# Transformer layer: windowed attention, gated MLP, feed-forward and per-layer gating

A Trainium2 kernel in Tile, and a series of changes to it. Each change is traced through the code, then its result is given.

Weights stream in blocks of eight 128×128 tiles through the three `st` slots; `split_block` turns each block into float32r high and low parts on ScalarE and VectorE, and `mm` adds three products per weight tile into a two-bank PSUM tile. Activations live in 74 slots of tag `s`, and single-bank PSUM tiles of tag `ax` serve the attention, the normalisation sums and the gated MLP. `wtile` walks `ORDER`; at each block after the first it loads the block three ahead and splits the block two ahead, and at every block it calls `tick`, which advances each background generator by one `yield`. Tile places the semaphore waits between engines and DMAs and hands a slot on when the last access of its former tile is done.

## The inputs

The reference program's inputs, by name, type and shape:

~~~text
x_prompt: float32 [1, 512, 2048]
x_sample: float32 [8, 1, 2048]
p_prompt: float32 [1, 1, 512, 256]
p_sample: float32 [1, 8, 1, 256]
state_attn_k: float32 [1, 8, 128, 4, 64]
state_attn_v: float32 [1, 8, 128, 4, 64]
state_conv: float32 [1, 8, 2, 11264]
attn_norm_w: float32 [1, 2048]
w_in: float32 [1, 2048, 3584]
q_norm_w: float32 [1, 64]
k_norm_w: float32 [1, 64]
attn_sinks: float32 [1, 16]
sgu_norm_w: float32 [1, 1024]
sgu_w: float32 [1, 4, 128, 128]
sgu_b: float32 [1, 4, 128]
w_br_attn: float32 [1, 1024, 2048]
w_br_gm: float32 [1, 1024, 2048]
w_gate: float32 [1, 2048, 4096]
b_gate: float32 [1, 4096]
w_out: float32 [1, 2048, 2048]
ffn_norm_w: float32 [1, 2048]
w_up: float32 [1, 2048, 11264]
conv_w: float32 [1, 3, 11264]
conv_b: float32 [1, 11264]
w_down: float32 [1, 5632, 2048]
ple_norm_w: float32 [1, 2048]
w_ple_gate: float32 [1, 2048, 2048]
w_ple_proj: float32 [1, 256, 2048]
~~~

## The kernel

This version passes the check below. Parts that the changes do not touch are left out, as marked.

~~~python
from contextlib import ExitStack
import numpy as np
import concourse.bass as bass
import concourse.tile as tile
from concourse import mybir
F32 = mybir.dt.float32
F32R = mybir.dt.float32r
AF = mybir.ActivationFunctionType
ALU = mybir.AluOpType
D = 2048
KD = D // 128
S = 512
NS = 8
NT = S + NS
HW = NT // 2
HP = S // 2
HS = NS // 2
NH = 16
HD = 64
NKV = 4
W = 128
GW = D // 2
KG = GW // 128
NG = 4
FF = (11 * D) // 4
KF = FF // 128
PD = 256
KP = PD // 128
EPS = 1e-6
SLOT = 538
NSLOT = 74
BLK = 8
N_IN = 28
K_TILES = (8, 9)
V_TILES = (10, 11)
Q_TILES = tuple(range(8))
GU_TILES = tuple(range(12, 20))
GV_TILES = tuple(range(20, 28))
MIX_TILES = (Q_TILES[0],) + sum(((Q_TILES[i + 1], GV_TILES[i]) for i in range(7)), ()) + GV_TILES[7:] + GU_TILES
FF_CHUNKS = (7, 7, 6, 6, 6, 6, 6)
SLOPES = np.exp2(-8.0 * np.arange(1, NH + 1, dtype=np.float32) / np.float32(NH)).astype(np.float32)
def ff_chunks():
    out, a = [], 0
    for n in FF_CHUNKS:
        out.append(list(range(a, a + n)))
        a += n
    return out
def paired(name, n0, n1, nk):
    seq = []
    for k in range(nk - 2):
        seq += [(name, k, n0), (name, k, n1)]
    return seq + [(name, k, n) for n in (n0, n1) for k in (nk - 2, nk - 1)]
def weight_order():
    o = []
    def nt(name, n, ks):
        o.extend((name, k, n) for k in ks)
# ... lines 57 to 68 left out
    for c in range(len(ch)):
        for i, j in enumerate(ch[c]):
            nt("up", j, range(KD))
            nt("up", KF + j, range(KD))
            if i == 0 and c > 0:
                for n in range(KD):
                    nt("down", n, ch[c - 1])
# ... lines 76 to 82 left out
ORDER = weight_order()
NB = len(ORDER) // BLK
assert NB * BLK == len(ORDER)
CV = {}
_c = 0
# ... lines 88 to 91 left out
NCV = _c
class Kernel:
    def __init__(self, ctx, tc, a):
# ... lines 95 to 99 left out
        self.stp = ctx.enter_context(tc.tile_pool(name="stp", bufs=3))
        self.sp = ctx.enter_context(tc.tile_pool(name="sp", bufs=NSLOT))
        self.cp = ctx.enter_context(tc.tile_pool(name="cp", bufs=1))
        self.smp = ctx.enter_context(tc.tile_pool(name="smp", bufs=2))
        self.mmp = ctx.enter_context(tc.tile_pool(name="mmp", bufs=2, space=bass.MemoryType.PSUM))
        self.axp = ctx.enter_context(tc.tile_pool(name="axp", bufs=4, space=bass.MemoryType.PSUM))
        self.pos = 0
        self.st = {}
        self.hi = {}
# ... lines 109 to 111 left out
    def nm(self, s):
        self.uid += 1
        return f"{s}_{self.uid}"
    def slot(self, dt=F32, name="s"):
        return self.sp.tile([128, SLOT], dt, tag="s", name=self.nm(name))
    def small(self, w, tag=None, p=128):
        return self.smp.tile([128, w], F32, tag=tag or f"w{w}", name=self.nm("sm"))
    def aux(self, name="ax"):
        return self.axp.tile([128, 512], F32, tag="ax", name=self.nm(name))
    def mmps(self):
        return self.mmp.tile([128, 2, 512], F32, tag="mm", name=self.nm("mm"))
    @staticmethod
    def v2(t, p0=0, p1=128):
        return t[p0:p1, 0:NT].rearrange("p (h w) -> p h w", h=2)
    @staticmethod
    def pv(ps):
        return ps[:, :, 0:HW]
    @staticmethod
    def cols(t, c, p0=0, p1=128):
        o = (c // 2) * HW + (c % 2) * 128
        return t[p0:p1, o:o + 128]
    def col(self, name, i=0, p0=0, p1=128):
        o, _ = CV[name]
        return self.cv[p0:p1, o + i:o + i + 1]
    def load_block(self, b):
        if b >= NB:
            return
        t = self.stp.tile([128, BLK * 128], F32, tag="st", name=f"st{b}")
        self.nc.sync.dma_start(t, self.a["w"][b])
        self.st[b] = t
    def split_block(self, b, part=(0, BLK)):
        if b >= NB:
            return
        t = self.st[b]
        if part[0] == 0:
            self.hi[b] = self.stp.tile([128, BLK * 128], F32R, tag="hi", name=f"hi{b}")
            self.lo[b] = self.stp.tile([128, BLK * 128], F32R, tag="lo", name=f"lo{b}")
        c = slice(part[0] * 128, part[1] * 128)
        hi, lo = self.hi[b], self.lo[b]
        self.nc.scalar.copy(hi[:, c], t[:, c])
        self.nc.vector.tensor_sub(lo[:, c], t[:, c], hi[:, c].bitcast(F32))
        if part[1] == BLK:
            del self.st[b]
    def block_start(self, b):
        if b > 0:
            self.load_block(b + 3)
            self.split_block(b + 2)
        self.tick()
    def tick(self):
        for g in list(self.bg):
            try:
                next(g)
            except StopIteration:
                self.bg.remove(g)
    def drain(self, g):
        if g in self.bg:
            for _ in g:
                pass
            self.bg.remove(g)
    def wtile(self, key):
        assert ORDER[self.pos] == key, (self.pos, ORDER[self.pos], key)
        b, j = divmod(self.pos, BLK)
        if j == 0:
            self.hi.pop(b - 1, None)
            self.lo.pop(b - 1, None)
            self.block_start(b)
        self.pos += 1
        s = slice(j * 128, (j + 1) * 128)
        return self.hi[b][:, s], self.lo[b][:, s]
    def mm(self, ps, key, x, start, stop):
        whi, wlo = self.wtile(key)
        xh, xl = self.v2(x[0]), self.v2(x[1])
        mm = self.nc.tensor.matmul
        for h in range(2):
            mm(ps[:, h, 0:HW], lhsT=whi, rhs=xh[:, h, :], start=start, stop=False)
        for h in range(2):
            mm(ps[:, h, 0:HW], lhsT=whi, rhs=xl[:, h, :], start=False, stop=False)
        for h in range(2):
            mm(ps[:, h, 0:HW], lhsT=wlo, rhs=xh[:, h, :], start=False, stop=stop)
    def ntile(self, name, n, ks, xs):
        ps = self.mmps()
        ks = list(ks)
        for i, k in enumerate(ks):
            self.mm(ps, (name, k, n), xs[k], i == 0, i == len(ks) - 1)
        return ps
    def split(self, src_v, name, scale=None):
        nc = self.nc
        hi, lo = self.slot(F32R, name + "h"), self.slot(F32R, name + "l")
        if scale is None:
            nc.scalar.copy(self.v2(hi), src_v)
            nc.vector.tensor_sub(self.v2(lo), src_v, self.v2(hi).bitcast(F32))
        else:
            nc.scalar.activation(self.v2(hi), src_v, AF.Copy, scale=scale)
            nc.vector.scalar_tensor_tensor(out=self.v2(lo), in0=src_v, scalar=scale, in1=self.v2(hi).bitcast(F32),
                                           op0=ALU.mult, op1=ALU.subtract)
        return hi, lo
    def rsqrt_rows(self, pss, out, factor, quick=False):
# ... lines 209 to 211 left out
        for h in range(2):
            nc.vector.tensor_scalar(out=v[:, h * HW:(h + 1) * HW], in0=pss[h], scalar1=factor, scalar2=EPS,
                                    op0=ALU.mult, op1=ALU.add)
        nc.vector.reciprocal(y[:, 0:HW], v[:, 0:HW])
        yield from slow
        nc.vector.reciprocal(y[:, HW:NT], v[:, HW:NT])
        yield from slow
        nc.scalar.activation(y[:, 0:NT], y[:, 0:NT], AF.Sqrt)
# ... lines 220 to 224 left out
    def ss_matmul(self, acc):
        pss = []
        for h in range(2):
            p = self.aux("ss")
            self.nc.tensor.matmul(p[:, 0:HW], lhsT=self.ones, rhs=acc[:, h * HW:(h + 1) * HW], start=True, stop=True)
            pss.append(p[:, 0:HW])
        return pss
    def norm_chain(self, acc, out):
        yield
        pss = self.ss_matmul(acc)
        yield from self.rsqrt_rows(pss, out, 1.0 / D, quick=True)
    def add_square(self, acc, src, first):
        nc = self.nc
        if first:
            nc.scalar.activation(acc[:, 0:NT], src[:, 0:NT], AF.Square)
        else:
            t = self.slot(name="sq")
            nc.scalar.activation(t[:, 0:NT], src[:, 0:NT], AF.Square)
            nc.vector.tensor_add(acc[:, 0:NT], acc[:, 0:NT], t[:, 0:NT])
    def run(self):
        nc, a = self.nc, self.a
        cp = self.cp
        self.ident = cp.tile([128, 128], F32, name="ident")
        self.ones = cp.tile([128, 128], F32, name="ones")
        self.cv = cp.tile([128, NCV], F32, name="cvt")
        nc.vector.memset(self.ones, 1.0)
        self.mhalf = cp.tile([128, 64], F32, name="mhalf")
        nc.scalar.activation(self.mhalf, self.ones[:, 0:64], AF.Copy, scale=-0.5)
        x = [self.slot(name="x") for _ in range(KD)]
        na = CV["an"][1]
        def load_x(*ks):
            for k in ks:
                nc.sync.dma_start(x[k][:, 0:NT], a["x"][k])
        t = self.stp.tile([128, BLK * 128], F32, tag="st", name="st0")
        self.st[0] = t
        def load_w0(i, j):
            nc.sync.dma_start(t[:, i * 128:j * 128], a["w"][0][:, i * 128:j * 128])
        load_x(0)
        nc.sync.dma_start(self.cv[:, 0:na], a["cv"][:, 0:na])
        load_w0(0, 2)
        load_x(1)
        load_w0(2, 4)
        load_x(2)
        load_w0(4, BLK)
        load_x(3)
        self.load_block(1)
        load_x(4, 5, 6, 7)
        self.load_block(2)
        load_x(*range(8, 12))
        def late_loads():
            self.load_block(3)
            load_x(*range(12, KD))
            nc.sync.dma_start(self.cv[:, na:], a["cv"][:, na:])
            nc.sync.dma_start(self.ident, a["ident"])
        self.late_loads = late_loads
        with ExitStack() as c2:
            self.atp = c2.enter_context(self.tc.tile_pool(name="atp", bufs=1, reuse_waits="tile"))
            self.front(x)
        with ExitStack() as c2:
            self.gmp = c2.enter_context(self.tc.tile_pool(name="gmp", bufs=1, reuse_waits="tile"))
            self.gates()
        self.w_out()
        with ExitStack() as c2:
            self.ffp = c2.enter_context(self.tc.tile_pool(name="ffp", bufs=1, reuse_waits="tile"))
            self.ffn()
        self.ple()
        assert self.pos == len(ORDER)
    def front(self, x):
        nc, a = self.nc, self.a
        atp = self.atp
        xn = []
        self.R = self.slot(name="R1")
        ps = [self.mmps(), self.mmps()]
        def xsplit(*ks):
            xn.extend(self.split(self.v2(x[k]), "xn", scale=self.col("an", k)) for k in ks)
        xsplit(0)
        self.split_block(0, (0, 2))
        xsplit(1)
        self.split_block(0, (2, 4))
        xsplit(2)
        self.split_block(0, (4, BLK))
        self.late_loads()
        self.dist = atp.tile([128, 256], F32, name="dist")
        nc.sync.dma_start(self.dist, a["dist"])
        self.halfm = atp.tile([128, 128], F32, name="halfm")
        nc.sync.dma_start(self.halfm, a["halfm"])
        xsplit(3)
        self.split_block(1)
        xsplit(*range(4, 8))
        self.split_block(2)
        xsplit(*range(8, 12))
        for key in paired("in", K_TILES[0], K_TILES[1], KD):
            k = key[1]
            w = 0 if key[2] == K_TILES[0] else 1
            self.mm(ps[w], key, xn[k], k == 0, k == KD - 1)
            if self.pos == BLK + 1:
                xsplit(*range(12, KD))
            if w == 0 and k == KD - 1:
                kr = [self.slot(name="k0")]
                nc.scalar.copy(self.v2(kr[0]), self.pv(ps[0]))
        kr.append(self.slot(name="k1"))
        nc.scalar.copy(self.v2(kr[1]), self.pv(ps[1]))
        self.xn = xn
        self.kr = kr
        self.rsq = [None] * 8
        self.qt = [None] * 8
        self.vt = [None] * 2
        self.zt = {}
        self.qs = atp.tile([128, 8, NS], F32, name="qs")
        self.attn_done = False
        self.norm_done = self.samp_done = False
        self.kp = []
# ... lines 337 to 345 left out
        self.kns = self.atp.tile([128, 2, NS], F32, name="kns")
        self.vns = self.atp.tile([128, 2, NS], F32, name="vns")
# ... lines 348 to 351 left out
        for n in MIX_TILES:
# ... lines 353 to 361 left out
            if self.attn_done:
                nc.scalar.activation(z[:, 0:NT], z[:, 0:NT], AF.Gelu_apprx_tanh)
                self.zt[n] = (z, True)
            else:
                self.zt[n] = (z, False)
# ... lines 367 to 400 left out
    def norm1(self, x):
# ... lines 402 to 413 left out
        self.rtok = self.atp.tile([128, 4], F32, name="rtok")
        nc.gpsimd.tensor_tensor(out=self.rtok, in0=rt, in1=self.mhalf[:, 0:4], op=ALU.pow)
        self.r2tok = self.atp.tile([128, 4], F32, name="r2tok")
        nc.vector.tensor_mul(self.r2tok, self.rtok, self.rtok)
        self.r8tok = self.atp.tile([128, 4], F32, name="r8tok")
# ... lines 419 to 442 left out
    def q_scale(self, j, sq):
# ... lines 444 to 459 left out
        rs = self.atp.tile([128, 8], F32, tag="rsq", bufs=8, name=self.nm("rsq"))
# ... lines 461 to 537 left out
    def head_bias(self, j, par):
        t, i4 = divmod(j, 4)
        h = (2 * t + par) * 4 + i4
        bh = self.atp.tile([128, 256], F32, tag="bh", bufs=3, name=self.nm("bh"))
        self.nc.gpsimd.tensor_scalar(out=bh, in0=self.dist, scalar1=float(SLOPES[h]), scalar2=None, op0=ALU.mult)
        self.bh[j, par] = bh
# ... lines 544 to 551 left out
        def keys(kt, c):
            if c == 0:
                return kt[:, 0:128]
            if c == 1:
                return kt[:, 0:256]
            if c == 2:
                return kt[:, 128:128 + 2 * 132].rearrange("p (a b) -> p a b", a=2)[:, :, 0:128]
            return kt[:, HW:HW + 256]
# ... lines 560 to 618 left out
    def head_pv(self, d):
        nc = self.nc
        j, par, t = d["j"], d["par"], d["t"]
        r0, r1 = par * 64, par * 64 + 64
        po = self.aux("po")
        vv = self.vv[2 * t + par]
        for kb in range(4):
            ph, pl = d["pt"][kb // 2]
            o = (kb % 2) * 256
            w = 256 if kb < 3 else 128
            for n, pp in enumerate((ph, pl)):
                nc.tensor.matmul(po[:, kb * 128:kb * 128 + w], lhsT=vv[:, kb * 128:(kb + 1) * 128], rhs=pp[:, o:o + w],
                                 start=kb == 0 and n == 0, stop=kb == 3 and n == 1, skip_group_check=True)
        if self.at[j] is None:
            self.at[j] = (self.slot(F32R, "ah"), self.slot(F32R, "al"))
# ... lines 634 to 643 left out
    def attn_sample(self):
        nc, a, atp = self.nc, self.a, self.atp
        while len(self.kp) < 4:
            yield
        def t128(name):
            return atp.tile([128, 128], F32, tag="t128", bufs=5, name=self.nm(name))
        kT = []
        for t in range(2):
            row = []
            for s in range(2):
                z = self.slot(name="kT")
                nc.sync.dma_start(z[:, 0:512], a["skT"][t, s])
                nc.gpsimd.dma_start(a["sk_o"][t, s], z[:, 0:512])
                row.append(z)
            kT.append(row)
        qr = t128("qr")
        q3 = qr[:, 0:64].rearrange("p (j h w) -> p j h w", j=8, h=2)
        for h in range(2):
            nc.vector.tensor_tensor(out=q3[:, :, h, :], in0=self.qs[:, :, h * HS:(h + 1) * HS],
                                    in1=self.R[:, h * HW + HP:(h + 1) * HW].rearrange("p (o w) -> p o w", o=1).to_broadcast([128, 8, HS]),
                                    op=ALU.mult)
        qe = t128("qe")
        nc.gpsimd.memset(qe, 0.0)
        yield
        for par in range(2):
            r0, r1 = par * 64, par * 64 + 64
            for t in range(2):
                dst = qe[r0:r1, t * 64:(t + 1) * 64].rearrange("p (b r i) -> p b r i", b=NS, r=2)[:, :, par, :]
                nc.vector.tensor_copy(dst, qr[r0:r1, t * 32:(t + 1) * 32].rearrange("p (i b) -> p b i", i=4))
        sq = t128("qsq")
        nc.scalar.activation(sq, qe, AF.Square)
        nc.vector.tensor_scalar(out=qe, in0=qe, scalar1=self.col("qn"), scalar2=HD ** -0.5, op0=ALU.mult, op1=ALU.mult)
        en = t128("en")
        def per_b(z, t):
            return z[:, t * 64:(t + 1) * 64].rearrange("p (b r) -> p b r", b=NS)
        def bc_b(z, t):
            return z[:, t, :].rearrange("p (b o) -> p b o", o=1).to_broadcast([128, NS, 8])
        for t in range(2):
            nc.vector.tensor_tensor(out=per_b(en, t), in0=per_b(qe, t), in1=bc_b(self.kns, t), op=ALU.mult)
        yield
        yield
        p = self.aux("sT")
        for t in range(2):
            for b in range(NS):
                o = t * 64 + b * 8
                nc.tensor.matmul(p[:, o:o + 8], lhsT=kT[t][b // 4][:, (b % 4) * 128:(b % 4) * 128 + 128], rhs=qe[:, o:o + 8],
                                 start=True, stop=True)
            yield
        sT = t128("sT")
        nc.scalar.copy(sT, p[:, 0:128])
        pn = self.aux("sn")
        nc.tensor.matmul(pn[:, 0:1], lhsT=en, rhs=self.ones[:, 0:1], start=True, stop=True)
        nc.tensor.matmul(pn[:, 2:3], lhsT=sq, rhs=self.ones[:, 0:1], start=True, stop=True)
        sn = self.small(4, "sn")
        nc.vector.tensor_scalar(out=sn[:, 1:2], in0=pn[:, 2:3], scalar1=1.0 / HD, scalar2=EPS, op0=ALU.mult, op1=ALU.add)
        nc.gpsimd.tensor_tensor(out=sn[:, 2:3], in0=sn[:, 1:2], in1=self.mhalf[:, 0:1], op=ALU.pow)
        nc.vector.tensor_mul(sn[:, 0:1], pn[:, 0:1], sn[:, 2:3])
        dr = t128("dr")
        nc.sync.dma_start(dr, a["drow"])
        sv = []
        for s in range(4):
            z = self.slot(name="sv")
            nc.sync.dma_start(z[:, 0:512], a["sv"][s])
            nc.gpsimd.dma_start(a["sv_o"][s], z[:, 0:512])
            sv.append(z)
        yield
        p = self.aux("sS")
        nc.tensor.transpose(p[:, 0:128], sT, self.ident)
        sc = t128("sc")
        m = self.small(4, "m")
        nc.scalar.activation(sc, p[:, 0:128], AF.Copy, scale=sn[:, 2:3])
        nc.vector.tensor_tensor_reduce(out=sc, in0=sc, in1=dr, scale=1.0, scalar=self.col("sinkrow"),
                                       op0=ALU.add, op1=ALU.max, accum_out=m[:, 0:1])
        nm = self.small(4, "nm")
# ... lines 718 to 728 left out
        dg = t128("dg")
        nc.vector.tensor_scalar(out=dg, in0=self.ident, scalar1=es[:, 0:1], scalar2=rd[:, 0:1], op0=ALU.mult, op1=ALU.mult)
        yield
        yield
        p = self.aux("sP")
        nc.tensor.transpose(p[:, 0:128], sc, self.ident)
        pT = t128("pT")
        nc.scalar.copy(pT, p[:, 0:128])
        pb = self.aux("pb")
        nc.tensor.matmul(pb[:, 0:128], lhsT=self.ones, rhs=dg, start=True, stop=True)
        ov = t128("ov")
        for t in range(2):
            nc.vector.tensor_tensor(out=per_b(ov, t), in0=per_b(pb, t), in1=bc_b(self.vns, t), op=ALU.mult)
        yield
        p = self.aux("sO")
        for t in range(2):
            for b in range(NS):
                o = t * 64 + b * 8
                nc.tensor.matmul(p[:, o:o + 8], lhsT=sv[b // 2][:, (b % 2) * 256 + t * 128:(b % 2) * 256 + t * 128 + 128],
                                 rhs=pT[:, o:o + 8], start=True, stop=True)
            yield
        self.ov = atp.tile([128, 128], F32, name="ov")
        nc.vector.tensor_tensor(out=self.ov, in0=p[:, 0:128], in1=ov, op=ALU.add)
        self.samp_done = True
    def sample_scatter(self):
        nc, ov = self.nc, self.ov
        for j in range(8):
            t, i4 = divmod(j, 4)
            ah, al = self.at[j]
            for par in range(2):
                r0, r1 = par * 64, par * 64 + 64
                src = ov[r0:r1, t * 64:(t + 1) * 64].rearrange("p (h w r) -> p h w r", h=2, r=8)[:, :, :, par * 4 + i4]
                hv = self.v2(ah, r0, r1)[:, :, HP:HW]
                nc.scalar.copy(hv, src)
                nc.vector.tensor_sub(self.v2(al, r0, r1)[:, :, HP:HW], src, hv.bitcast(F32))
    def gmlp(self):
        nc, a = self.nc, self.a
# ... lines 766 to 772 left out
        wt = self.slot(name="wt")
        nc.sync.dma_start(wt[:, 0:512], a["sguwT"])
        nw = [self.slot(name="nw") for _ in range(2)]
        for i in range(2):
            nc.sync.dma_start(nw[i][:, 0:512], a["sgunw"][:, i * 512:(i + 1) * 512])
        bb = self.gmp.tile([128, NG * 128], F32, name="bb")
        nc.sync.dma_start(bb, a["sgub"])
        wm = self.slot(name="wm")
        nc.gpsimd.affine_select(out=wm[:, 0:512].rearrange("p (g t) -> p g t", g=NG), in_=wt[:, 0:512].rearrange("p (g t) -> p g t", g=NG),
                                pattern=[[0, NG], [1, 128]], compare_op=ALU.is_ge, fill=0.0, base=0, channel_multiplier=-1)
        gvs = self.gmp.tile([128, KG, NS], F32, name="gvs")
        for d in range(KG):
            nc.gpsimd.tensor_copy(gvs[:, d, :].rearrange("p (h w) -> p h w", h=2), self.v2(gv[d])[:, :, HP:HW])
        yield
        whl = self.gmp.tile([128, NG * 256], F32R, name="whl")
# ... lines 788 to 791 left out
        def stats(banks, np_):
            st = self.small(12, "bst")
            for i in range(2):
                nc.vector.bn_stats(out=st[0:np_, i * 6:(i + 1) * 6], in_=banks[i][0:np_, :])
            ag = self.small(2, "bag")
            nc.vector.bn_aggr(out=ag[0:np_], in_=st[0:np_].rearrange("p (a b) -> p a b", a=2))
            ve = self.small(1, "ve")
            nc.vector.tensor_scalar(out=ve[0:np_], in0=ag[0:np_, 1:2], scalar1=EPS, scalar2=None, op0=ALU.add)
            rs = self.small(1, "lrs")
            nc.gpsimd.tensor_tensor(out=rs[0:np_], in0=ve[0:np_], in1=self.mhalf[0:np_, 0:1], op=ALU.pow)
            return ag, rs
        for c in range(4):
            banks = [self.aux("g0"), self.aux("g1")]
            for d in range(KG):
                nc.tensor.transpose(banks[d // 4][:, (d % 4) * 128:(d % 4) * 128 + 128], self.cols(gv[d], c), self.ident)
            ag, rs = stats(banks, 128)
            yield
            for d in range(KG):
                nc.vector.tensor_scalar(out=self.cols(gv[d], c), in0=banks[d // 4][:, (d % 4) * 128:(d % 4) * 128 + 128],
                                        scalar1=ag[:, 0:1], scalar2=rs[:, 0:1], op0=ALU.subtract, op1=ALU.mult)
            yield
        def tok(t):
            return self.v2(t)[:, :, 0:HP].rearrange("p h (c w) -> p h c w", c=2)
        def bc(z):
            return z.rearrange("p (h c w) -> p h c w", h=1, c=1).to_broadcast([128, 2, 2, 128])
        for d in range(KG):
            w = nw[d // 4][:, (d % 4) * 128:(d % 4) * 128 + 128]
            nc.vector.tensor_tensor(out=tok(gv[d]), in0=tok(gv[d]), in1=bc(w), op=ALU.mult)
            nc.gpsimd.dma_start(a["gp_o"][:, d * 128:(d + 1) * 128], self.cols(gv[d], 3))
            h, l = self.split(self.v2(gv[d]), "gn")
            yield
            yield
            ps = [self.aux("mx") for _ in range(2)]
            gr = d // 2
            for c in range(4):
                o = ps[c // 2][:, (c % 2) * 256:(c % 2) * 256 + 256]
                nc.tensor.matmul(o, lhsT=self.cols(h, c), rhs=whl[:, gr * 256:(gr + 1) * 256], start=True, stop=False)
                nc.tensor.matmul(o[:, 0:128], lhsT=self.cols(l, c), rhs=whl[:, gr * 256:gr * 256 + 128], start=False, stop=True)
            t = self.slot(name="mx")
            bg = bb[:, gr * 128:(gr + 1) * 128].rearrange("p (c w) -> p c w", c=1).to_broadcast([128, 2, 128])
            for b in range(2):
                tb = t[:, b * 256:(b + 1) * 256].rearrange("p (c w) -> p c w", c=2)
                pb = ps[b].rearrange("p (c x w) -> p c x w", c=2, x=2)
                nc.vector.tensor_tensor(out=tb, in0=pb[:, :, 0, :], in1=bg, op=ALU.add)
                nc.vector.tensor_tensor(out=tb, in0=pb[:, :, 1, :], in1=tb, op=ALU.add)
            u = self.v2(gu[d])[:, :, 0:HP]
            nc.vector.tensor_mul(u, u, t[:, 0:512].rearrange("p (h w) -> p h w", h=2))
            yield
        banks = [self.aux("g0"), self.aux("g1")]
        for d in range(KG):
            nc.tensor.transpose(banks[d // 4][0:NS, (d % 4) * 128:(d % 4) * 128 + 128], gvs[:, d, :], self.ident)
        g = [self.slot(name="gn") for _ in range(2)]
        ag, rs = stats(banks, NS)
        dgs = self.gmp.tile([NS, NG * NS], F32, name="dgs")
        for i in range(2):
            nc.vector.tensor_scalar(out=g[i][0:NS, 0:512], in0=banks[i][0:NS, :], scalar1=ag[0:NS, 0:1], scalar2=rs[0:NS, 0:1],
                                    op0=ALU.subtract, op1=ALU.mult)
            nc.vector.tensor_mul(g[i][0:NS, 0:512], g[i][0:NS, 0:512], nw[i][0:NS, 0:512])
            nc.gpsimd.dma_start(a["gs_o"][:, i * 512:(i + 1) * 512], g[i][0:NS, 0:512])
        for gr in range(NG):
            nc.vector.tensor_scalar(out=dgs[:, gr * NS:(gr + 1) * NS], in0=self.ident[0:NS, 0:NS],
                                    scalar1=self.col("w00", gr, 0, NS), scalar2=None, op0=ALU.mult)
        yield
        yield
        p = self.aux("gx")
        for d in range(KG):
            gr = d // 2
            nc.tensor.matmul(p[:, d * NS:(d + 1) * NS], lhsT=g[d // 4][0:NS, (d % 4) * 128:(d % 4) * 128 + 128],
                             rhs=dgs[:, gr * NS:(gr + 1) * NS], start=True, stop=True)
        for d in range(KG):
            u = self.v2(gu[d])[:, :, HP:HW]
            nc.vector.scalar_tensor_tensor(out=u, in0=p[:, d * NS:(d + 1) * NS].rearrange("p (h w) -> p h w", h=2),
                                           scalar=self.col("b0", d // 2), in1=u, op0=ALU.add, op1=ALU.mult)
        self.gu = gu
    def w_out(self):
# ... lines 867 to 871 left out
        def load(n):
            if n < KD:
                xs[n] = self.slot(name="xr")
                nc.sync.dma_start(xs[n][:, 0:NT], a["x"][n])
        load(0)
        load(1)
# ... lines 878 to 892 left out
    def conv_half(self, p, n):
# ... lines 894 to 899 left out
        R = self.v2(self.R)
# ... lines 901 to 912 left out
    def ffn(self):
        nc, a = self.nc, self.a
        self.sc = self.ffp.tile([128, 2 * KF, 2 * NS], F32, name="sct")
        nc.sync.dma_start(self.sc, a["sc"])
        nc.gpsimd.dma_start(a["sc_o"], self.sc)
        self.cst = self.ffp.tile([128, 2 * KF, 2 + NS], F32, name="cst")
# ... lines 919 to 922 left out
        def down(c, f, last):
# ... lines 924 to 932 left out
            if last:
                for n in range(early, KD):
                    xw.append(self.split(self.v2(self.x1[n]), "yw", scale=self.col("pn", n)))
            return xw
        for c in range(len(ch)):
            f = {}
            for i, j in enumerate(ch[c]):
# ... lines 940 to 948 left out
                sm = lambda z: z[:, S + 2:S + 2 + 3 * NS].rearrange("p (h w r) -> p h w r", h=2, r=3)[:, :, :, 0]
                nc.vector.tensor_mul(fv[:, :, HP:HW], sm(tg), sm(tu))
                if j == ch[-1][-1]:
                    fl = fv
                else:
                    f[j] = self.split(fv, "f")
                if i == 0 and c > 0:
                    down(c - 1, prev, False)
                if c == len(ch) - 1 and i == 1:
                    pt = []
                    for k in range(KP):
                        t = self.slot(name="p")
                        nc.sync.dma_start(t[:, 0:NT], a["p"][k])
                        pt.append(t)
                if c == len(ch) - 1 and i == 3:
                    pt = [self.split(self.v2(t), "p") for t in pt]
            prev = f
        nc.gpsimd.dma_start(a["cst_o"], self.cst)
        self.xw = None
        self.pp = []
# ... lines 969 to 975 left out
        self.acc = self.slot(name="acc3")
        self.xw = down(len(ch) - 1, prev, True)
        self.R = self.slot(name="R3")
        self.gr = self.norm_chain(self.acc, self.R)
        self.bg.append(self.gr)
    def ple(self):
        nc, a = self.nc, self.a
        for n in range(KD - 1):
            p = self.ntile("pgate", n, range(KD), self.xw)
            self.drain(self.gr)
            g = self.slot(name="pg")
            nc.vector.tensor_mul(self.v2(g), self.pv(p), self.v2(self.R))
            nc.scalar.activation(g[:, 0:NT], g[:, 0:NT], AF.Sigmoid)
            nc.vector.tensor_mul(g[:, 0:NT], g[:, 0:NT], self.pp[n][:, 0:NT])
            nc.vector.tensor_add(g[:, 0:NT], g[:, 0:NT], self.x1[n][:, 0:NT])
            nc.sync.dma_start(a["y_o"][n], g[:, 0:NT])
        n = KD - 1
        w = [self.wtile(("pgate", k, n)) for k in range(KD)]
        g = self.slot(name="pg")
        for h in range(2):
            p = self.aux("pl")
            c = slice(h * HW, (h + 1) * HW)
            for k in range(KD):
                (wh, wl), (xh, xl) = w[k], self.xw[k]
                for i, (ww, xx) in enumerate(((wh, xh), (wh, xl), (wl, xh))):
                    nc.tensor.matmul(p[:, 0:HW], lhsT=ww, rhs=xx[:, c], start=k == 0 and i == 0, stop=k == KD - 1 and i == 2)
            gc = g[:, c]
            nc.vector.tensor_mul(gc, p[:, 0:HW], self.R[:, c])
            nc.scalar.activation(gc, gc, AF.Sigmoid)
            nc.vector.tensor_mul(gc, gc, self.pp[n][:, c])
            nc.vector.tensor_add(gc, gc, self.x1[n][:, c])
            nc.sync.dma_start(a["y_o"][n][:, c], gc)
def head_columns():
    idx = []
    for t in range(2):
        for i4 in range(4):
            for par in range(2):
                h = (2 * t + par) * 4 + i4
                idx.extend(range(h * HD, (h + 1) * HD))
    return np.array(idx)
def tokens_T(prompt, sample):
    z = np.concatenate([prompt[:HP], sample[:HS], prompt[HP:], sample[HS:]], axis=0)
    return np.ascontiguousarray(z.T.reshape(-1, 128, NT))
def from_tokens_T(y):
    z = y.reshape(-1, NT).T
    return np.concatenate([z[:HP], z[HW:HW + HP]], axis=0), np.concatenate([z[HP:HW], z[HW + HP:]], axis=0)
def host_inputs(i):
    f = lambda n: np.asarray(i[n])
# ... lines 1024 to 1029 left out
    }
    ws = np.empty((NB, 128, BLK, 128), np.float32)
    for q, (name, k, n) in enumerate(ORDER):
        ws[q // BLK, :, q % BLK, :] = mats[name][k * 128:(k + 1) * 128, n * 128:(n + 1) * 128]
    cv = np.zeros((128, NCV), np.float32)
    def put(name, z):
        o, w = CV[name]
        cv[:, o:o + w] = z
    def colm(z):
        return np.asarray(z).reshape(-1, 128).T
# ... lines 1040 to 1046 left out
    put("qn", np.tile(f("q_norm_w")[0], 2)[:, None])
    put("kn", np.tile(f("k_norm_w")[0], 2)[:, None])
# ... lines 1049 to 1053 left out
    put("b0", f("sgu_b")[0, :, 0][None, :])
    half = np.arange(128) // 64
    put("sel2", (half[:, None] == np.arange(2)[None, :]) * np.float32(1.0 / HD))
    d = 128 + np.arange(128)[:, None] - np.arange(256)[None, :]
    dist = np.where((d >= 0) & (d <= W), -d.astype(np.float32), np.float32(-1e32)).astype(np.float32)
    drow = (-SLOPES[rows][:, None] * (W - np.arange(W, dtype=np.float32))[None, :]).astype(np.float32)
    sk = f("state_attn_k")[0]
# ... lines 1061 to 1074 left out
OUTS = {
# ... lines 1076 to 1078 left out
def kernel(**inputs):
# ... lines 1080 to 1083 left out
    for name, v in host_inputs(inputs).items():
        v = np.ascontiguousarray(v, dtype=np.float32)
        arrays[f"in_{name}"] = v
        aps[name] = nc.dram_tensor(f"in_{name}", v.shape, F32, kind="ExternalInput").ap()
    for name, shape in OUTS.items():
        aps[name] = nc.dram_tensor(f"out_{name}", shape, F32, kind="ExternalOutput").ap()
# ... lines 1090 to 1108 left out
~~~

## The check

Each version is built for the chip and then run in the instruction-level simulator with its race detector on. The run must end, and the outputs must be finite and agree with the reference within bounds. A version can fail by a data race (a PSUM bank conflict among them), a semaphore race, a deadlock, NaN or inf, wrong values, a read of memory that it has not written, or a refusal by the build. The simulator fills memory that was never written with NaN and refuses most reads of bytes that still belong to an earlier tile. Tile gives a tile its slot at its first write; tiles of one tag take their slots in the order in which the code first writes them, while other ready work may be reordered; a deadlock over slots is found when the kernel is built.

## Change 1, to the kernel above

~~~diff
--- before.py
+++ after.py
@@ -30,6 +30,7 @@
 SLOT = 538
 NSLOT = 74
 BLK = 8
+NWARM = 1
 N_IN = 28
 K_TILES = (8, 9)
 V_TILES = (10, 11)
@@ -271,12 +272,10 @@
         load_x(4, 5, 6, 7)
         self.load_block(2)
         load_x(*range(8, 12))
-        def late_loads():
-            self.load_block(3)
-            load_x(*range(12, KD))
-            nc.sync.dma_start(self.cv[:, na:], a["cv"][:, na:])
-            nc.sync.dma_start(self.ident, a["ident"])
-        self.late_loads = late_loads
+        self.load_block(3)
+        load_x(*range(12, KD))
+        nc.sync.dma_start(self.cv[:, na:], a["cv"][:, na:])
+        nc.sync.dma_start(self.ident, a["ident"])
         with ExitStack() as c2:
             self.atp = c2.enter_context(self.tc.tile_pool(name="atp", bufs=1, reuse_waits="tile"))
             self.front(x)
@@ -292,6 +291,10 @@
     def front(self, x):
         nc, a = self.nc, self.a
         atp = self.atp
+        self.dist = atp.tile([128, 256], F32, name="dist")
+        nc.sync.dma_start(self.dist, a["dist"])
+        self.halfm = atp.tile([128, 128], F32, name="halfm")
+        nc.sync.dma_start(self.halfm, a["halfm"])
         xn = []
         self.R = self.slot(name="R1")
         ps = [self.mmps(), self.mmps()]
@@ -303,16 +306,14 @@
         self.split_block(0, (2, 4))
         xsplit(2)
         self.split_block(0, (4, BLK))
-        self.late_loads()
-        self.dist = atp.tile([128, 256], F32, name="dist")
-        nc.sync.dma_start(self.dist, a["dist"])
-        self.halfm = atp.tile([128, 128], F32, name="halfm")
-        nc.sync.dma_start(self.halfm, a["halfm"])
         xsplit(3)
         self.split_block(1)
         xsplit(*range(4, 8))
         self.split_block(2)
         xsplit(*range(8, 12))
+        warm = self.aux("warm")
+        for _ in range(NWARM):
+            nc.tensor.matmul(warm[:, 0:128], lhsT=self.ones, rhs=self.ones, start=True, stop=True)
         for key in paired("in", K_TILES[0], K_TILES[1], KD):
             k = key[1]
             w = 0 if key[2] == K_TILES[0] else 1
@@ -681,14 +682,12 @@
         for t in range(2):
             nc.vector.tensor_tensor(out=per_b(en, t), in0=per_b(qe, t), in1=bc_b(self.kns, t), op=ALU.mult)
         yield
-        yield
         p = self.aux("sT")
         for t in range(2):
             for b in range(NS):
                 o = t * 64 + b * 8
                 nc.tensor.matmul(p[:, o:o + 8], lhsT=kT[t][b // 4][:, (b % 4) * 128:(b % 4) * 128 + 128], rhs=qe[:, o:o + 8],
                                  start=True, stop=True)
-            yield
         sT = t128("sT")
         nc.scalar.copy(sT, p[:, 0:128])
         pn = self.aux("sn")
@@ -746,7 +745,6 @@
                 o = t * 64 + b * 8
                 nc.tensor.matmul(p[:, o:o + 8], lhsT=sv[b // 2][:, (b % 2) * 256 + t * 128:(b % 2) * 256 + t * 128 + 128],
                                  rhs=pT[:, o:o + 8], start=True, stop=True)
-            yield
         self.ov = atp.tile([128, 128], F32, name="ov")
         nc.vector.tensor_tensor(out=self.ov, in0=p[:, 0:128], in1=ov, op=ALU.add)
         self.samp_done = True
@@ -819,7 +817,6 @@
             nc.vector.tensor_tensor(out=tok(gv[d]), in0=tok(gv[d]), in1=bc(w), op=ALU.mult)
             nc.gpsimd.dma_start(a["gp_o"][:, d * 128:(d + 1) * 128], self.cols(gv[d], 3))
             h, l = self.split(self.v2(gv[d]), "gn")
-            yield
             yield
             ps = [self.aux("mx") for _ in range(2)]
             gr = d // 2
@@ -991,16 +988,16 @@
             nc.sync.dma_start(a["y_o"][n], g[:, 0:NT])
         n = KD - 1
         w = [self.wtile(("pgate", k, n)) for k in range(KD)]
+        p = self.mmps()
         g = self.slot(name="pg")
         for h in range(2):
-            p = self.aux("pl")
             c = slice(h * HW, (h + 1) * HW)
             for k in range(KD):
                 (wh, wl), (xh, xl) = w[k], self.xw[k]
                 for i, (ww, xx) in enumerate(((wh, xh), (wh, xl), (wl, xh))):
-                    nc.tensor.matmul(p[:, 0:HW], lhsT=ww, rhs=xx[:, c], start=k == 0 and i == 0, stop=k == KD - 1 and i == 2)
+                    nc.tensor.matmul(p[:, h, 0:HW], lhsT=ww, rhs=xx[:, c], start=k == 0 and i == 0, stop=k == KD - 1 and i == 2)
             gc = g[:, c]
-            nc.vector.tensor_mul(gc, p[:, 0:HW], self.R[:, c])
+            nc.vector.tensor_mul(gc, p[:, h, 0:HW], self.R[:, c])
             nc.scalar.activation(gc, gc, AF.Sigmoid)
             nc.vector.tensor_mul(gc, gc, self.pp[n][:, c])
             nc.vector.tensor_add(gc, gc, self.x1[n][:, c])
~~~

The change issues block 3 and the other loads of `late_loads` before `front`, adds a warm-up matmul, removes four yields from `attn_sample` and `gmlp`, and moves the last `pgate` tile to `mmps`. Two things are to be checked: whether `st3` can obtain a `st` slot when its load precedes `split_block(0)` in the code, and whether the earlier `s` and `ax` allocations in `attn_sample` can always be freed.

`stp` has `bufs=3`, so tag `st` has three slots. `run` first writes `st0`, `st1` and `st2`, then calls `self.load_block(3)`, the fourth first write, before any read of an `st` tile in the code. The slot of `st0` returns only after `self.split_block(0, (4, BLK))`, which `front` issues on ScalarE and VectorE behind `xsplit(0)`, `xsplit(1)` and `xsplit(2)`.

The load of `st3` is on the sync queue, and `load_x(*range(12, KD))` is behind it. `x[12]` to `x[15]` carry tag `s`, as do the `xn` tiles that `xsplit(0)` writes, and first writes of one tag keep code order. The circle closes: `st3` waits for `st0`, `st0` for its split, the split behind `xn`, `xn` for `x[12]`, and `x[12]` behind `st3`. Three of three slots stay held.

In `attn_sample`, the `kT` and `sv` tiles follow `x[12]` in the `s` order, and the `sT` matmuls that fill `ax` read `kT`. The removed yields do not decide; the build stops at `st3`.

Verdict: it deadlocks.

Result: the version deadlocked.

~~~text
DeadlockException: Deadlock detected!
Tile st3_118 (needed by I-119, InstDMACopy from kernel.py::141) is waiting for a slot of tag 'st' of pool 'stp' (bufs=3); all of that tag's slots are held by st0_97, st1_106, st2_112.
If the tiles on a line above must be live at the same time, raise bufs= for their tag or give some of them another tag.
  line 1087, in kernel: with tile.TileContext(nc) as tc, ExitStack() as ctx:
~~~

## Change 2, to the kernel above

~~~diff
--- before.py
+++ after.py
@@ -153,8 +153,8 @@
         if part[1] == BLK:
             del self.st[b]
     def block_start(self, b):
+        self.load_block(b + 3)
         if b > 0:
-            self.load_block(b + 3)
             self.split_block(b + 2)
         self.tick()
     def tick(self):
@@ -247,36 +247,28 @@
         self.ident = cp.tile([128, 128], F32, name="ident")
         self.ones = cp.tile([128, 128], F32, name="ones")
         self.cv = cp.tile([128, NCV], F32, name="cvt")
-        nc.vector.memset(self.ones, 1.0)
-        self.mhalf = cp.tile([128, 64], F32, name="mhalf")
-        nc.scalar.activation(self.mhalf, self.ones[:, 0:64], AF.Copy, scale=-0.5)
         x = [self.slot(name="x") for _ in range(KD)]
         na = CV["an"][1]
+        nc.scalar.dma_start(self.cv[:, 0:na], a["cv"][:, 0:na])
+        half = BLK * 64
         def load_x(*ks):
             for k in ks:
                 nc.sync.dma_start(x[k][:, 0:NT], a["x"][k])
         t = self.stp.tile([128, BLK * 128], F32, tag="st", name="st0")
         self.st[0] = t
-        def load_w0(i, j):
-            nc.sync.dma_start(t[:, i * 128:j * 128], a["w"][0][:, i * 128:j * 128])
-        load_x(0)
-        nc.sync.dma_start(self.cv[:, 0:na], a["cv"][:, 0:na])
-        load_w0(0, 2)
-        load_x(1)
-        load_w0(2, 4)
-        load_x(2)
-        load_w0(4, BLK)
-        load_x(3)
+        nc.sync.dma_start(t[:, 0:half], a["w"][0][:, 0:half])
+        load_x(0, 1)
+        nc.sync.dma_start(t[:, half:2 * half], a["w"][0][:, half:2 * half])
+        load_x(2, 3)
         self.load_block(1)
         load_x(4, 5, 6, 7)
         self.load_block(2)
-        load_x(*range(8, 12))
-        def late_loads():
-            self.load_block(3)
-            load_x(*range(12, KD))
-            nc.sync.dma_start(self.cv[:, na:], a["cv"][:, na:])
-            nc.sync.dma_start(self.ident, a["ident"])
-        self.late_loads = late_loads
+        load_x(*range(8, KD))
+        nc.gpsimd.dma_start(self.cv[:, na:], a["cv"][:, na:])
+        nc.gpsimd.dma_start(self.ident, a["ident"])
+        nc.gpsimd.memset(self.ones, 1.0)
+        self.mhalf = cp.tile([128, 64], F32, name="mhalf")
+        nc.gpsimd.memset(self.mhalf, -0.5)
         with ExitStack() as c2:
             self.atp = c2.enter_context(self.tc.tile_pool(name="atp", bufs=1, reuse_waits="tile"))
             self.front(x)
@@ -292,23 +284,20 @@
     def front(self, x):
         nc, a = self.nc, self.a
         atp = self.atp
+        self.dist = atp.tile([128, 256], F32, name="dist")
+        nc.gpsimd.dma_start(self.dist, a["dist"])
+        self.halfm = atp.tile([128, 128], F32, name="halfm")
+        nc.gpsimd.dma_start(self.halfm, a["halfm"])
         xn = []
         self.R = self.slot(name="R1")
         ps = [self.mmps(), self.mmps()]
         def xsplit(*ks):
             xn.extend(self.split(self.v2(x[k]), "xn", scale=self.col("an", k)) for k in ks)
-        xsplit(0)
-        self.split_block(0, (0, 2))
-        xsplit(1)
-        self.split_block(0, (2, 4))
-        xsplit(2)
-        self.split_block(0, (4, BLK))
-        self.late_loads()
-        self.dist = atp.tile([128, 256], F32, name="dist")
-        nc.sync.dma_start(self.dist, a["dist"])
-        self.halfm = atp.tile([128, 128], F32, name="halfm")
-        nc.sync.dma_start(self.halfm, a["halfm"])
-        xsplit(3)
+        h = BLK // 2
+        self.split_block(0, (0, h))
+        xsplit(0, 1)
+        self.split_block(0, (h, BLK))
+        xsplit(2, 3)
         self.split_block(1)
         xsplit(*range(4, 8))
         self.split_block(2)
@@ -316,9 +305,9 @@
         for key in paired("in", K_TILES[0], K_TILES[1], KD):
             k = key[1]
             w = 0 if key[2] == K_TILES[0] else 1
+            if self.pos == BLK:
+                xsplit(*range(12, KD))
             self.mm(ps[w], key, xn[k], k == 0, k == KD - 1)
-            if self.pos == BLK + 1:
-                xsplit(*range(12, KD))
             if w == 0 and k == KD - 1:
                 kr = [self.slot(name="k0")]
                 nc.scalar.copy(self.v2(kr[0]), self.pv(ps[0]))
@@ -681,7 +670,6 @@
         for t in range(2):
             nc.vector.tensor_tensor(out=per_b(en, t), in0=per_b(qe, t), in1=bc_b(self.kns, t), op=ALU.mult)
         yield
-        yield
         p = self.aux("sT")
         for t in range(2):
             for b in range(NS):
@@ -819,7 +807,6 @@
             nc.vector.tensor_tensor(out=tok(gv[d]), in0=tok(gv[d]), in1=bc(w), op=ALU.mult)
             nc.gpsimd.dma_start(a["gp_o"][:, d * 128:(d + 1) * 128], self.cols(gv[d], 3))
             h, l = self.split(self.v2(gv[d]), "gn")
-            yield
             yield
             ps = [self.aux("mx") for _ in range(2)]
             gr = d // 2
@@ -991,16 +978,16 @@
             nc.sync.dma_start(a["y_o"][n], g[:, 0:NT])
         n = KD - 1
         w = [self.wtile(("pgate", k, n)) for k in range(KD)]
+        p = self.mmps()
         g = self.slot(name="pg")
         for h in range(2):
-            p = self.aux("pl")
             c = slice(h * HW, (h + 1) * HW)
             for k in range(KD):
                 (wh, wl), (xh, xl) = w[k], self.xw[k]
                 for i, (ww, xx) in enumerate(((wh, xh), (wh, xl), (wl, xh))):
-                    nc.tensor.matmul(p[:, 0:HW], lhsT=ww, rhs=xx[:, c], start=k == 0 and i == 0, stop=k == KD - 1 and i == 2)
+                    nc.tensor.matmul(p[:, h, 0:HW], lhsT=ww, rhs=xx[:, c], start=k == 0 and i == 0, stop=k == KD - 1 and i == 2)
             gc = g[:, c]
-            nc.vector.tensor_mul(gc, p[:, 0:HW], self.R[:, c])
+            nc.vector.tensor_mul(gc, p[:, h, 0:HW], self.R[:, c])
             nc.scalar.activation(gc, gc, AF.Sigmoid)
             nc.vector.tensor_mul(gc, gc, self.pp[n][:, c])
             nc.vector.tensor_add(gc, gc, self.x1[n][:, c])
~~~

The change spreads startup loads over three queues, sets constants on gpsimd, loads block 3 from `block_start(0)`, reorders startup splits, drops two yields, and accumulates the last `pgate` tile in `mmps`. Two things are to be checked: whether the `st` slot that `load_block(3)` needs is freed by splits independent of that load, and whether both halves of `p` accumulate and are read independently.

`front` calls `split_block(0, (0, h))`, `split_block(0, (h, BLK))`, `split_block(1)` and `split_block(2)` before the loop whose first `wtile` enters `block_start(0)`. When `load_block(3)` asks for a fourth `st` tile, the three slots have had their last reads in the code. Those splits read `st0` to `st2`, whose loads precede that of `st3` on sync, as do all sixteen `x` loads. They write three `hi` and three `lo` tiles into three slots each. The twelve `xsplit` tile pairs take 24 `s` slots beside 16 for `x`, 40 of 74, and their scale arrives on the scalar queue. None of this needs `st3`, so a slot returns.

`p` is `[128, 2, 512]` fp32, so each half fills its own 2 KiB bank. Each half gets 48 matmuls over 260 columns, with `start` only at `k == 0 and i == 0`. The Trainium skill's PSUM page limits that clearing to the one bank. VectorE reads `p[:, 0, 0:HW]` while TensorE writes the other bank, so neither half disturbs the other.

Verdict: it passes the check.

Result: the version passed the check.

## Change 3, to the kernel above

~~~diff
--- before.py
+++ after.py
@@ -30,6 +30,7 @@
 SLOT = 538
 NSLOT = 74
 BLK = 8
+NWARM = 1
 N_IN = 28
 K_TILES = (8, 9)
 V_TILES = (10, 11)
@@ -271,12 +272,10 @@
         load_x(4, 5, 6, 7)
         self.load_block(2)
         load_x(*range(8, 12))
-        def late_loads():
-            self.load_block(3)
-            load_x(*range(12, KD))
-            nc.sync.dma_start(self.cv[:, na:], a["cv"][:, na:])
-            nc.sync.dma_start(self.ident, a["ident"])
-        self.late_loads = late_loads
+        self.load_block(3)
+        load_x(*range(12, KD))
+        nc.sync.dma_start(self.cv[:, na:], a["cv"][:, na:])
+        nc.sync.dma_start(self.ident, a["ident"])
         with ExitStack() as c2:
             self.atp = c2.enter_context(self.tc.tile_pool(name="atp", bufs=1, reuse_waits="tile"))
             self.front(x)
@@ -292,6 +291,10 @@
     def front(self, x):
         nc, a = self.nc, self.a
         atp = self.atp
+        self.dist = atp.tile([128, 256], F32, name="dist")
+        nc.sync.dma_start(self.dist, a["dist"])
+        self.halfm = atp.tile([128, 128], F32, name="halfm")
+        nc.sync.dma_start(self.halfm, a["halfm"])
         xn = []
         self.R = self.slot(name="R1")
         ps = [self.mmps(), self.mmps()]
@@ -303,16 +306,14 @@
         self.split_block(0, (2, 4))
         xsplit(2)
         self.split_block(0, (4, BLK))
-        self.late_loads()
-        self.dist = atp.tile([128, 256], F32, name="dist")
-        nc.sync.dma_start(self.dist, a["dist"])
-        self.halfm = atp.tile([128, 128], F32, name="halfm")
-        nc.sync.dma_start(self.halfm, a["halfm"])
         xsplit(3)
         self.split_block(1)
         xsplit(*range(4, 8))
         self.split_block(2)
         xsplit(*range(8, 12))
+        warm = self.aux("warm")
+        for _ in range(NWARM):
+            nc.tensor.matmul(warm[:, 0:128], lhsT=self.ones, rhs=self.ones, start=True, stop=True)
         for key in paired("in", K_TILES[0], K_TILES[1], KD):
             k = key[1]
             w = 0 if key[2] == K_TILES[0] else 1
@@ -746,7 +747,6 @@
                 o = t * 64 + b * 8
                 nc.tensor.matmul(p[:, o:o + 8], lhsT=sv[b // 2][:, (b % 2) * 256 + t * 128:(b % 2) * 256 + t * 128 + 128],
                                  rhs=pT[:, o:o + 8], start=True, stop=True)
-            yield
         self.ov = atp.tile([128, 128], F32, name="ov")
         nc.vector.tensor_tensor(out=self.ov, in0=p[:, 0:128], in1=ov, op=ALU.add)
         self.samp_done = True
@@ -819,7 +819,6 @@
             nc.vector.tensor_tensor(out=tok(gv[d]), in0=tok(gv[d]), in1=bc(w), op=ALU.mult)
             nc.gpsimd.dma_start(a["gp_o"][:, d * 128:(d + 1) * 128], self.cols(gv[d], 3))
             h, l = self.split(self.v2(gv[d]), "gn")
-            yield
             yield
             ps = [self.aux("mx") for _ in range(2)]
             gr = d // 2
@@ -991,16 +990,16 @@
             nc.sync.dma_start(a["y_o"][n], g[:, 0:NT])
         n = KD - 1
         w = [self.wtile(("pgate", k, n)) for k in range(KD)]
+        p = self.mmps()
         g = self.slot(name="pg")
         for h in range(2):
-            p = self.aux("pl")
             c = slice(h * HW, (h + 1) * HW)
             for k in range(KD):
                 (wh, wl), (xh, xl) = w[k], self.xw[k]
                 for i, (ww, xx) in enumerate(((wh, xh), (wh, xl), (wl, xh))):
-                    nc.tensor.matmul(p[:, 0:HW], lhsT=ww, rhs=xx[:, c], start=k == 0 and i == 0, stop=k == KD - 1 and i == 2)
+                    nc.tensor.matmul(p[:, h, 0:HW], lhsT=ww, rhs=xx[:, c], start=k == 0 and i == 0, stop=k == KD - 1 and i == 2)
             gc = g[:, c]
-            nc.vector.tensor_mul(gc, p[:, 0:HW], self.R[:, c])
+            nc.vector.tensor_mul(gc, p[:, h, 0:HW], self.R[:, c])
             nc.scalar.activation(gc, gc, AF.Sigmoid)
             nc.vector.tensor_mul(gc, gc, self.pp[n][:, c])
             nc.vector.tensor_add(gc, gc, self.x1[n][:, c])
~~~

The change issues block 3 and the other loads of `late_loads` before `front`, adds a warm-up matmul, removes one yield each from `attn_sample` and `gmlp`, and moves the last `pgate` tile to `mmps`. Two things are to be checked: whether `st3` can obtain a `st` slot when its load precedes `split_block(0)` in the code, and whether `gmlp`'s earlier `ax` and `s` allocations can always be freed.

Tag `st` has three slots, from `bufs=3` on `stp`. In `run` the loads of `st0`, `st1` and `st2` take them, and `self.load_block(3)` follows before `self.front(x)` is called. Every read of an `st` tile is in `split_block`, so at that line no slot has had its last read. `st0` needs `self.split_block(0, (4, BLK))`, which comes after `xsplit(0)` to `xsplit(2)` on ScalarE and VectorE.

`load_x(*range(12, KD))` is on sync behind the load of `st3`. It first writes `x[12]` to `x[15]`, tag `s`, and the code writes the `xn` tiles of `xsplit(0)`, also tag `s`, after them; first writes of one tag keep that order. So `st3` waits for the split of block 0, that split stands behind `xsplit(0)`, `xsplit(0)` waits for `x[15]`, and `x[15]` stands behind `st3`. All three slots stay held.

`gmlp` allocates `wt`, `nw`, `h` and `l` from tag `s` behind those same `x` tiles, and its `mx` matmuls in `ax` read `h` and `l`. Its missing yield decides nothing, because the circle at `st3` is met first.

Verdict: it deadlocks.

Result: the version deadlocked.

~~~text
DeadlockException: Deadlock detected!
Tile st3_118 (needed by I-119, InstDMACopy from kernel.py::141) is waiting for a slot of tag 'st' of pool 'stp' (bufs=3); all of that tag's slots are held by st0_97, st1_106, st2_112.
If the tiles on a line above must be live at the same time, raise bufs= for their tag or give some of them another tag.
  line 1089, in kernel: with tile.TileContext(nc) as tc, ExitStack() as ctx:
~~~
